# A change to a kernel

A Trainium2 kernel in Tile for eight cores. Each change is traced through the code before it is run; then its result is given, and at the end why.

## The inputs

From the reference program:

~~~python
D_MODEL = 1024
BATCH = 1
SEQ = 256
DEPTH = 1
N_META = 16
CONV_W = D_MODEL // 2
CONV_GROUPS = 8
LRU_W = D_MODEL // 2
LRU_HEADS = 8
D_MIX = CONV_W + LRU_W
D_IN = 2 * CONV_W + 2 * LRU_W
CONV_K = 31
LRU_CONV_K = 4
RG_C = 8.0
N_EXPERTS = 32
TOP_K = 4
D_EXPERT = D_MODEL
SWIGLU_ALPHA = 1.702
SWIGLU_LIMIT = 7.0
NORM_EPS = 1e-6
LN_EPS = 1e-5
kernel_name = "hymba_conformer_rglru_moe_block"
_drawn_inputs = setup_float32
def setup_float32(seed: int = 0) -> dict:
    key = jax.random.key(0)
    ks = jax.random.split(key, 24)
    f32 = jnp.float32
    L = DEPTH
    nrm = lambda k, shape, fan_in: jax.random.normal(k, shape, f32) * (fan_in ** -0.5)
    small = lambda k, shape, s=0.02: jax.random.normal(k, shape, f32) * s
    blk = LRU_W // LRU_HEADS
    u = jax.random.uniform(ks[14], (L, LRU_W), f32, 0.9, 0.999)
    a0 = u ** (1.0 / RG_C)
    lam = jnp.log(a0) - jnp.log1p(-a0)
    return {
        "x": jax.random.normal(ks[0], (BATCH, SEQ, D_MODEL), f32),
        "meta_tokens": jax.random.normal(ks[1], (N_META, D_MODEL), f32),
        "g_mix": 1.0 + small(ks[2], (L, D_MODEL)),
        "w_in": nrm(ks[3], (L, D_MODEL, D_IN), D_MODEL),
        "conv_dw_w": nrm(ks[4], (L, CONV_K, CONV_W), CONV_K),
        "conv_dw_b": small(ks[5], (L, CONV_W)),
        "conv_ln_g": 1.0 + small(ks[6], (L, CONV_W)),
        "conv_ln_b": small(ks[7], (L, CONV_W)),
        "lru_conv_w": nrm(ks[8], (L, LRU_CONV_K, LRU_W), LRU_CONV_K),
        "lru_conv_b": small(ks[9], (L, LRU_W)),
        "lru_wa": nrm(ks[10], (L, LRU_HEADS, blk, blk), blk),
        "lru_ba": small(ks[11], (L, LRU_W)),
        "lru_wx": nrm(ks[12], (L, LRU_HEADS, blk, blk), blk),
        "lru_bx": small(ks[13], (L, LRU_W)),
        "lru_lambda": lam,
        "w_out": nrm(ks[15], (L, D_MIX, D_MODEL), D_MIX),
        "g_ffn": 1.0 + small(ks[16], (L, D_MODEL)),
        "w_router": nrm(ks[17], (L, D_MODEL, N_EXPERTS), D_MODEL),
        "b_router": small(ks[18], (L, N_EXPERTS), 0.01),
        "w_gate_up": nrm(ks[19], (L, N_EXPERTS, D_MODEL, 2 * D_EXPERT), D_MODEL),
        "b_gate_up": small(ks[20], (L, N_EXPERTS, 2 * D_EXPERT)),
        "w_down": nrm(ks[21], (L, N_EXPERTS, D_EXPERT, D_MODEL), D_EXPERT),
        "b_down": small(ks[22], (L, N_EXPERTS, D_MODEL)),
        "g_final": 1.0 + small(ks[23], (D_MODEL,)),
    }
def setup_float32(seed=0):
    import zlib
    import numpy as np
    out = dict(_drawn_inputs(seed))
    spreads = {}
    factors = {'lru_ba': 14.985, 'lru_bx': 10.75, 'b_gate_up': 5.563, 'b_down': 6.398, 'g_final': 8.45}
    for name, (base, spread) in spreads.items():
        noise = np.random.default_rng([zlib.crc32(name.encode()), seed]).standard_normal(out[name].shape)
        drawn = base * np.exp(spread * noise) if base else spread * noise
        out[name] = __import__('jax').numpy.asarray(drawn.astype(out[name].dtype))
    for name, factor in factors.items():
        out[name] = (out[name] * factor).astype(out[name].dtype)
    return out
def setup_inputs():
    return {k: jnp.asarray(v).astype(jnp.bfloat16) for k, v in setup_float32(0).items()}
~~~

## The kernel

This version passes the check below.

~~~python
import concourse.bass as bass
import concourse.tile as tile
from concourse import mybir
A = ("core_a", "core_b", "hbm")
F32 = mybir.dt.float32
BF = mybir.dt.bfloat16
OP = mybir.AluOpType
AF = mybir.ActivationFunctionType
GROUPS = [list(range(8))]
T = 272
NM = 16
C = 64
EXTRA = 256 - C
def input_shard_spec():
    return {
        "conv_dw_w": (None, None, A),
        "conv_dw_b": (None, A),
        "conv_ln_g": (None, A),
        "conv_ln_b": (None, A),
        "lru_conv_w": (None, None, A),
        "lru_conv_b": (None, A),
        "lru_wa": (None, A, None, None),
        "lru_ba": (None, A),
        "lru_wx": (None, A, None, None),
        "lru_bx": (None, A),
        "lru_lambda": (None, A),
        "w_out": (None, None, A),
        "w_router": (None, A, None),
        "w_gate_up": (None, A, None, None),
        "b_gate_up": (None, A, None),
        "w_down": (None, A, None, None),
        "b_down": (None, A, None),
    }
class K:
    pass
def kernel(tc, ins, outs):
    nc = tc.nc
    with (
        tc.sbuf_pool(name="const", bufs=1) as cp,
        tc.sbuf_pool(name="w", bufs=30) as wp,
        tc.psum_pool(name="ps", bufs=8) as pp,
    ):
        body(tc, nc, ins, outs, cp, wp, pp)
def body(tc, nc, ins, outs, cp, wp, pp):
    V, S, G, PE, SP = nc.vector, nc.scalar, nc.gpsimd, nc.tensor, nc.sync
    def sb(name, shape, dt, tag=None):
        return cp.tile(shape, dt, name=name, tag=tag or name)
    def ps(name, shape, dt=F32):
        return pp.tile(shape, dt, name=name, tag="ps")
    pid = SP.partition_id()
    pid_v = V.partition_id()
    warm = sb("warm", [128, 512], BF)
    V.memset(warm[:, 0:128], 1.0)
    V.memset(warm[:, 128:512], 1.0)
    onesf = sb("onesf", [128, 128], F32)
    V.memset(onesf[:], 1.0)
    ones = warm[:, 0:128]
    ident = sb("ident", [128, 128], BF)
    G.affine_select(out=ident[:], in_=ones, pattern=[[-1, 128]], compare_op=OP.is_equal,
                    fill=0.0, base=0, channel_multiplier=1)
    identf = sb("identf", [128, 128], F32)
    G.affine_select(out=identf[:], in_=onesf[:], pattern=[[-1, 128]], compare_op=OP.is_equal,
                    fill=0.0, base=0, channel_multiplier=1)
    ssq = sb("ssq", [128, 3], F32)
    V.memset(ssq[:], 1.0)
    nh = sb("nh", [128, 7], F32)
    V.memset(nh[:, 0:6], -0.5)
    V.memset(nh[:, 6:7], 0.5)
    eps = sb("eps", [128, 1], F32)
    V.memset(eps[:], 1e-6)
    sm = sb("sm", [128, 18], F32)
    V.memset(sm[:, 16:17], 0.0)
    S.activation(sm[:, 17:18], sm[:, 16:17], AF.Tanh)
    def warmup(n):
        wps = ps("wps", [128, 512])
        for _ in range(n):
            PE.matmul(wps[:], lhsT=ones, rhs=warm[:], start=True, stop=True)
    pcb = sb("pcb", [128, 4], BF)
    for n, lo, c in (("lru_lambda", 64, 0), ("lru_conv_b", 64, 1), ("conv_ln_g", 0, 2), ("conv_ln_b", 0, 3), ("lru_ba", 64, 2), ("lru_bx", 64, 3)):
        G.dma_start(out=pcb[lo:lo + 64, c:c + 1], in_=ins[n][0:1, :].rearrange("a c -> c a"))
    lamb = pcb[64:128, 0:1]
    warmup(9)
    xm = sb("xm", [NM, 1024], BF)
    xt = sb("xt", [128, 2, 1024], BF, "t4a")
    x0 = ins["x"][0]
    for i in range(2):
        SP.dma_start(out=xt[:, i, :], in_=x0[i * 128:(i + 1) * 128, :])
    gro = sb("gro", [16, 128], BF)
    SP.dma_start(out=xm[:], in_=ins["meta_tokens"][:, :])
    SP.dma_start(out=gro[0:8, :], in_=ins["g_mix"][0].rearrange("(k p) -> k p", p=128))
    win = sb("win", [128, 8, 2, 128], BF, "t4b")
    w_in = ins["w_in"][0]
    for half, lo, base in ((0, 0, 0), (1, 0, 512), (0, 64, 1024), (1, 64, 1536)):
        SP.dma_start(
            out=win[:, :, half, lo:lo + 64],
            in_=w_in[:, bass.ds(pid * 64 + base, 64)].rearrange("(k p) c -> p k c", p=128),
        )
    wgu = ins["w_gate_up"][0]
    wdn = ins["w_down"][0]
    wt = {}
    wlast = {}
    flight = []
    def stream(key, src, shape=(128, 2048), view=None):
        t = wp.tile([128, 2048], BF, name="w", tag="w")
        dst = t[:] if view is None else view(t)
        bi = SP.dma_start(out=dst, in_=src)
        if len(flight) >= 3:
            tc.add_manual_dep(bi.ins, flight[-3].ins.name,
                              mybir.DependencyInfo(mybir.DependencyClass.Sync, mybir.DependencyReason.DATA),
                              reason="bounded weight queue")
        flight.append(bi)
        wt[key] = t
    def gu(e, k):
        stream(("g", e, k), wgu[e, k * 128:(k + 1) * 128, :])
    vr = sb("vr", [35, 128], BF)
    for n, r, c in (("conv_dw_w", 0, 31), ("lru_conv_w", 31, 4)):
        SP.dma_start(out=vr[r:r + c, :].rearrange("r (u c) -> r u c", u=2), in_=ins[n][0].unsqueeze(1).to_broadcast([c, 2, 64]))
    cdb = sb("cdb", [1, 64], BF)
    SP.dma_start(out=cdb[:], in_=ins["conv_dw_b"][0:1, :])
    for k in range(3):
        gu(0, k)
    wax = sb("wax", [128, 2, 64], BF)
    for q, n in enumerate(("lru_wa", "lru_wx")):
        SP.dma_start(out=wax[64:128, q, :], in_=ins[n][0, 0])
    wo = sb("wo", [128, 8, 128], BF)
    for hh in range(2):
        SP.dma_start(
            out=wo[hh * 64:hh * 64 + 64, :, :],
            in_=ins["w_out"][0, hh * 512:(hh + 1) * 512, :].rearrange("(r p) c -> p r c", p=64),
        )
    for k in range(3, 6):
        gu(0, k)
    for e in range(4):
        for k in range(8):
            if (e, k) >= (0, 6):
                gu(e, k)
    for b in range(4):
        for e in range(4):
            src = wdn[e, :, b * 256:(b + 1) * 256].rearrange("(f p) n -> p f n", p=128)
            if (b, e) == (3, 3):
                for f0, f1 in ((0, 4), (4, 7), (7, 8)):
                    stream(("d", e, b, f0), src[:, f0:f1, :],
                           view=lambda t: t[:, 0:(f1 - f0) * 256].rearrange("p (f n) -> p f n", f=f1 - f0))
                    for f in range(f0, f1):
                        wlast[f] = wt["d", e, b, f0][:, (f - f0) * 256:(f - f0 + 1) * 256]
            else:
                stream(("d", e, b), src, view=lambda t: t[:].rearrange("p (f n) -> p f n", f=8))
    gmp = ps("gmp", [128, 8])
    PE.matmul(gmp[:], lhsT=gro[0:8, :], rhs=ident[0:8, 0:8], start=True, stop=True)
    gmf = sb("gmf", [128, 8], F32)
    S.activation(gmf[:], gmp[:], AF.Copy)
    H = slice(64, 128)
    lam = lamb
    S.activation(sm[H, 0:1], lam, AF.Abs)
    S.activation(sm[H, 1:2], sm[H, 0:1], AF.Exp, scale=-1.0)
    G.tensor_scalar(out=sm[H, 2:3], in0=sm[H, 1:2], scalar1=1.0, scalar2=None, op0=OP.add)
    S.activation(sm[H, 3:4], sm[H, 2:3], AF.Ln)
    G.tensor_scalar(out=sm[H, 4:5], in0=sm[H, 2:3], scalar1=1.0, scalar2=None, op0=OP.subtract)
    G.tensor_scalar(out=sm[H, 5:6], in0=sm[H, 4:5], scalar1=1e-30, scalar2=None, op0=OP.max)
    V.reciprocal(sm[H, 5:6], sm[H, 5:6])
    G.tensor_tensor(out=sm[H, 5:6], in0=sm[H, 5:6], in1=sm[H, 1:2], op=OP.mult)
    G.tensor_tensor(out=sm[H, 5:6], in0=sm[H, 5:6], in1=sm[H, 3:4], op=OP.mult)
    G.tensor_scalar(out=sm[H, 6:7], in0=sm[H, 4:5], scalar1=0.0, scalar2=None, op0=OP.is_equal)
    G.tensor_tensor(out=sm[H, 6:7], in0=sm[H, 6:7], in1=sm[H, 1:2], op=OP.mult)
    G.tensor_tensor(out=sm[H, 5:6], in0=sm[H, 5:6], in1=sm[H, 6:7], op=OP.add)
    G.tensor_scalar(out=sm[H, 7:8], in0=lam, scalar1=-1.0, scalar2=0.0, op0=OP.mult, op1=OP.max)
    G.tensor_tensor(out=sm[H, 5:6], in0=sm[H, 5:6], in1=sm[H, 7:8], op=OP.add)
    G.tensor_scalar(out=sm[H, 8:9], in0=sm[H, 5:6], scalar1=-4.0, scalar2=None, op0=OP.mult)
    G.tensor_scalar(out=sm[H, 9:10], in0=sm[H, 5:6], scalar1=4.0, scalar2=None, op0=OP.mult)
    junk = sb("junk", [128, 1024], BF)
    xmj = sb("xmj", [128, 1024], BF, "dg")
    V.scalar_tensor_tensor(out=xmj[:], in0=xt[:, 0, :], scalar=1.0, in1=xt[:, 0, :], op0=OP.mult, op1=OP.mult, accum_out=ssq[:, 0:1])
    S.activation(junk[:], xt[:, 1, :], AF.Square, accum_out=ssq[:, 1:2])
    V.scalar_tensor_tensor(out=xmj[0:NM, :], in0=xm[:], scalar=1.0, in1=xm[:], op0=OP.mult, op1=OP.mult, accum_out=ssq[0:NM, 2:3])
    rst = sb("rst", [128, 3], F32)
    V.tensor_scalar(out=rst[:], in0=ssq[:], scalar1=1.0 / 1024, scalar2=1e-6, op0=OP.mult, op1=OP.add)
    G.tensor_tensor(out=rst[:], in0=rst[:], in1=nh[:, 0:3], op=OP.pow)
    Lo = slice(0, 64)
    identh = sb("identh", [128, 64], F32)
    V.tensor_scalar(out=identh[0:64, :], in0=identf[0:64, 0:64], scalar1=0.5, scalar2=None, op0=OP.mult)
    V.tensor_scalar(out=identh[64:128, :], in0=identf[64:128, 64:128], scalar1=0.5, scalar2=None, op0=OP.mult)
    xhl = sb("xhl", [128, 2, 8, T], BF, "t8")
    xh, xl = xhl[:, 0, :, :], xhl[:, 1, :, :]
    pz = [ps("pz0", [128, T]), ps("pz1", [128, T])]
    def zstep(k):
        for q, xx in enumerate((xh, xl)):
            for h in (1, 0):
                PE.matmul(pz[h][:], lhsT=win[:, k, h, :], rhs=xx[:, k, :], start=(k == 0 and q == 0), stop=(k == 7 and q == 1))
    for k in range(8):
        tp = ps("tp", [128, T], BF)
        PE.transpose(tp[:, 0:NM], xm[:, k * 128:(k + 1) * 128], ident[0:NM, 0:NM])
        for i in range(2):
            PE.transpose(tp[:, NM + i * 128:NM + (i + 1) * 128], xt[:, i, k * 128:(k + 1) * 128], ident[:])
        S.activation(xh[:, k, :], tp[:], AF.Copy, scale=gmf[:, k:k + 1])
        V.scalar_tensor_tensor(out=xl[:, k, :], in0=tp[:], scalar=gmf[:, k:k + 1], in1=xh[:, k, :],
                               op0=OP.mult, op1=OP.subtract)
        if k == 3:
            pvp = ps("pvp", [128, 35])
            PE.matmul(pvp[:], lhsT=vr[:], rhs=ident[0:35, 0:35], start=True, stop=True)
            pv = sb("pv", [128, 35], F32)
            S.activation(pv[:], pvp[:], AF.Copy)
            dg = sb("dg", [128, 31, 64], BF)
            for eng, j0, j1 in ((G, 0, 14), (V, 14, 23), (V, 23, 31)):
                eng.tensor_tensor(
                    out=dg[:, j0:j1, :],
                    in0=identh[:].unsqueeze(1).to_broadcast([128, j1 - j0, 64]),
                    in1=pv[:, j0:j1].unsqueeze(2).to_broadcast([128, j1 - j0, 64]),
                    op=OP.mult,
                )
            G.tensor_scalar(out=sm[H, 10:12], in0=pcb[H, 2:4], scalar1=0.5, scalar2=None, op0=OP.mult)
            G.tensor_scalar(out=sm[Lo, 12:14], in0=pcb[Lo, 2:4], scalar1=0.5, scalar2=None, op0=OP.mult)
            G.tensor_copy(sm[H, 16:17], pcb[H, 1:2])
        if k >= 3:
            zstep(k - 3)
    G.dma_start(out=gro[8:16, :], in_=ins["g_ffn"][0].rearrange("(k p) -> k p", p=128))
    wr = sb("wr", [128, 32], BF)
    G.dma_start(out=wr[:], in_=ins["w_router"][0])
    brt = sb("brt", [1, 32], BF)
    G.dma_start(out=brt[:], in_=ins["b_router"][0:1, :])
    bgu = sb("bgu", [8, 4, 256], BF)
    G.dma_start(out=bgu[:], in_=ins["b_gate_up"][0].rearrange("e (t n) -> t e n", t=8))
    bd = sb("bd", [4, 1024], BF)
    G.dma_start(out=bd[:], in_=ins["b_down"][0])
    gfin = sb("gfin", [128, 256], BF)
    gv = ins["g_final"][:].rearrange("(b n) -> b n", b=4)
    for b in range(4):
        G.dma_start(out=gfin[b * 32:(b + 1) * 32, :], in_=gv[b:b + 1, :].to_broadcast([32, 256]))
    trif = sb("trif", [128, 128], F32, "tf")
    G.affine_select(out=trif[:], in_=onesf[:], pattern=[[1, 128]], compare_op=OP.is_gt,
                    fill=0.0, base=0, channel_multiplier=-1)
    tri = sb("tri", [128, 128], BF)
    G.tensor_copy(tri[:], trif[:])
    blk = sb("blk", [128, 128], F32)
    id32 = sb("id32", [128, 32], F32)
    G.tensor_copy(id32[0:32, :], identf[0:32, 0:32])
    for u in range(1, 4):
        G.tensor_copy(id32[u * 32:u * 32 + 32, :], identf[u * 32:u * 32 + 32, u * 32:u * 32 + 32])
    G.tensor_copy(blk[:].rearrange("p (u v) -> p u v", u=4), id32[:].unsqueeze(1).to_broadcast([128, 4, 32]))
    d8f = sb("d8f", [8, 8, C], F32, "tf")
    G.memset(d8f[:], 1.0)
    G.affine_select(out=d8f[:], in_=d8f[:], pattern=[[-1, 8], [0, C]], compare_op=OP.is_equal,
                    fill=0.0, base=0, channel_multiplier=1)
    d8 = sb("d8", [8, 8 * C], BF)
    G.tensor_copy(d8[:], d8f[:].rearrange("p a b -> p (a b)"))
    iot = sb("iot", [128, C], BF)
    G.iota(iot[:], pattern=[[1, C]], base=0, channel_multiplier=0, allow_small_or_imprecise_dtypes=True)
    zw = sb("zw", [128, 256], BF)
    G.memset(zw[:], 0.0)
    zf = sb("zf", [128, 16], F32)
    V.tensor_reduce(out=zf[:], in_=identf[:].rearrange("p (u v) -> p v u", v=16), axis=mybir.AxisListType.X, op=OP.add)
    V.tensor_copy(zw[:, 128:144], zf[:])
    e0 = sb("e0", [128, 8], F32)
    G.memset(e0[:], 0.0)
    G.memset(e0[:, 0:1], 1.0)
    rbp = ps("rbp", [128, T])
    dr = sb("dr", [128, 3, 128], F32)
    for i in range(3):
        n = 128 if i < 2 else NM
        V.tensor_scalar(out=dr[0:n, i, 0:n], in0=identf[0:n, 0:n], scalar1=rst[0:n, i:i + 1], scalar2=None, op0=OP.mult)
        dst = rbp[:, NM + i * 128:NM + (i + 1) * 128] if i < 2 else rbp[:, 0:NM]
        PE.matmul(dst, lhsT=onesf[0:n, :], rhs=dr[0:n, i, 0:n], start=True, stop=True)
    rb = sb("rb", [128, T], F32)
    V.tensor_copy(rb[:], rbp[:])
    for k in range(5, 8):
        zstep(k)
    za = sb("za", [128, 3 + T], F32)
    V.memset(za[:, 0:3], 0.0)
    zb = sb("zb", [128, T], F32)
    V.tensor_tensor(out=zb[:], in0=pz[1][:], in1=rb[:], op=OP.mult)
    V.tensor_tensor(out=za[:, 3:], in0=pz[0][:], in1=rb[:], op=OP.mult)
    th = sb("th", [64, T], F32)
    S.activation(th[:], zb[Lo, :], AF.Tanh, scale=0.5)
    uc = sb("uc", [64, T], F32)
    V.scalar_tensor_tensor(out=uc[:], in0=th[:], scalar=1.0, in1=za[Lo, 3:], op0=OP.add, op1=OP.mult)
    uhl = sb("uhl", [128, 14 + T], BF)
    V.memset(uhl[:, 0:14], 0.0)
    V.tensor_copy(uhl[Lo, 14:], uc[:])
    V.tensor_tensor(out=uhl[H, 14:], in0=uc[:], in1=uhl[Lo, 14:], op=OP.subtract)
    cv = [ps("cv0", [128, 64]), ps("cv1", [128, 64])]
    for i in range(2):
        PE.matmul(cv[i][:], lhsT=ones[0:1, :], rhs=cdb[:], start=True, stop=False)
        for j in range(31):
            PE.matmul(cv[i][:], lhsT=uhl[:, 128 * i + j:128 * i + j + 128], rhs=dg[:, j, :], start=False, stop=(j == 30))
    st = sb("st", [128, 2, 6], F32)
    for i in range(2):
        V.bn_stats(st[:, i, :], cv[i][:])
    sta = sb("sta", [128, 8, 12], F32)
    with tc.collective(replica_groups=GROUPS, shared_outs=[sta[:]], sems=1) as cc:
        inc = cc.remote_dma_broadcast_einops(sta[:], st[:].rearrange("p a b -> p (a b)"), remote_sem=cc.sems[0], repeat="R p f -> S p R f")
        cc.wait_inc(cc.sems[0], inc, acquire=[sta[:]])
    g1 = sb("g1", [128, T], F32)
    S.activation(g1[H, :], zb[H, :], AF.Square)
    V.tensor_scalar(out=g1[H, :], in0=g1[H, :], scalar1=0.044715, scalar2=1.0, op0=OP.mult, op1=OP.add)
    V.tensor_tensor(out=g1[H, :], in0=g1[H, :], in1=zb[H, :], op=OP.mult)
    S.activation(g1[H, :], g1[H, :], AF.Tanh, scale=0.7978845608028654)
    V.scalar_tensor_tensor(out=g1[H, :], in0=g1[H, :], scalar=1.0, in1=zb[H, :], op0=OP.add, op1=OP.mult)
    lf = sb("lf", [128, T], F32)
    V.tensor_scalar(out=lf[H, :], in0=za[H, 0:T], scalar1=pv[H, 31:32], scalar2=sm[H, 16:17], op0=OP.mult, op1=OP.add)
    for j in range(1, 4):
        V.scalar_tensor_tensor(out=lf[H, :], in0=za[H, j:j + T], scalar=pv[H, 31 + j:32 + j], in1=lf[H, :], op0=OP.mult, op1=OP.add)
    lhl = sb("lhl", [128, 2, T], BF)
    V.tensor_copy(lhl[H, 0, :], lf[H, :])
    V.tensor_tensor(out=lhl[H, 1, :], in0=lf[H, :], in1=lhl[H, 0, :], op=OP.subtract)
    pg = [ps("pg0", [128, T]), ps("pg1", [128, T])]
    for q in range(2):
        for v in range(2):
            PE.matmul(pg[q][H, :], lhsT=wax[H, q, :], rhs=lhl[H, v, :], start=(v == 0), stop=(v == 1))
    tr_ = sb("tr_", [128, T], F32, "th")
    ti_ = sb("ti_", [128, T], F32, "uc")
    S.activation(tr_[H, :], pg[0][H, :], AF.Tanh, scale=0.5, bias=sm[H, 10:11])
    S.activation(ti_[H, :], pg[1][H, :], AF.Tanh, scale=0.5, bias=sm[H, 11:12])
    aa = sb("aa", [128, T], F32, "rb")
    S.activation(aa[H, :], tr_[H, :], AF.Exp, scale=sm[H, 8:9], bias=sm[H, 8:9])
    tl = sb("tl", [128, T], F32)
    S.activation(tl[H, :], tr_[H, :], AF.Tanh, scale=sm[H, 9:10], bias=sm[H, 9:10])
    a2 = sb("a2", [128, T], F32)
    V.tensor_tensor(out=a2[H, :], in0=aa[H, :], in1=aa[H, :], op=OP.mult)
    V.scalar_tensor_tensor(out=a2[H, :], in0=a2[H, :], scalar=1.0, in1=tl[H, :], op0=OP.add, op1=OP.mult)
    V.memset(a2[H, 0:1], 1.0)
    S.activation(a2[H, :], a2[H, :], AF.Sqrt)
    mv = sb("mv", [128, 2, 2], F32)
    lr = sb("lr", [128, 2], F32)
    for i in range(2):
        V.bn_aggr(mv[:, i, :], sta[:, :, i * 6:(i + 1) * 6])
    V.tensor_scalar(out=lr[:], in0=mv[:, :, 1], scalar1=1e-5, scalar2=None, op0=OP.add)
    G.tensor_tensor(out=lr[:], in0=lr[:], in1=nh[:, 0:2], op=OP.pow)
    xn = sb("xn", [128, 2, 64], F32)
    xnp = ps("xnp", [64, 256])
    for i in range(2):
        xn_i = V.tensor_scalar(out=xn[:, i, :], in0=cv[i][:], scalar1=mv[:, i, 0:1], scalar2=lr[:, i:i + 1], op0=OP.subtract, op1=OP.mult)
        PE.transpose(xnp[:, i * 128:(i + 1) * 128], xn[:, i, :], identf[:])
    mix = sb("mix", [128, 2, 256], BF)
    st_ = sb("st_", [64, 256], F32)
    sv_ = sb("sv_", [64, 256], F32)
    S.activation(st_[:], xnp[:], AF.Tanh, scale=sm[Lo, 12:13], bias=sm[Lo, 13:14])
    V.tensor_scalar(out=sv_[:], in0=xnp[:], scalar1=sm[Lo, 12:13], scalar2=sm[Lo, 13:14], op0=OP.mult, op1=OP.add)
    V.scalar_tensor_tensor(out=sv_[:], in0=st_[:], scalar=1.0, in1=sv_[:], op0=OP.add, op1=OP.mult)
    V.tensor_copy(mix[Lo, 0, :], sv_[:])
    V.tensor_tensor(out=mix[Lo, 1, :], in0=sv_[:], in1=mix[Lo, 0, :], op=OP.subtract)
    V.scalar_tensor_tensor(out=ti_[H, :], in0=ti_[H, :], scalar=1.0, in1=lf[H, :], op0=OP.add, op1=OP.mult)
    scan_i = V.tensor_tensor(out=ti_[H, :], in0=ti_[H, :], in1=a2[H, :], op=OP.mult)
    tc.add_manual_dep(scan_i.ins, xn_i.ins.name, mybir.DependencyInfo(mybir.DependencyClass.NoSync, mybir.DependencyReason.DATA), reason="layer norm first")
    hs = sb("hs", [128, T], F32, "za")
    V.tensor_tensor_scan(hs[H, :], aa[H, :], ti_[H, :], initial=0.0, op0=OP.mult, op1=OP.add)
    V.scalar_tensor_tensor(out=hs[H, NM:], in0=hs[H, NM:], scalar=0.25, in1=g1[H, NM:], op0=OP.mult, op1=OP.mult)
    V.tensor_copy(mix[H, 0, :], hs[H, NM:])
    V.tensor_tensor(out=mix[H, 1, :], in0=hs[H, NM:], in1=mix[H, 0, :], op=OP.subtract)
    ev = sb("ev", [128, 8, 512], BF, "t8")
    with tc.collective(replica_groups=GROUPS, shared_outs=[ev[:]], sems=1) as cc:
        inc = cc.remote_dma_broadcast_einops(ev[:], mix[:].rearrange("p a b -> p (a b)"), remote_sem=cc.sems[0], repeat="R p f -> S p R f")
        cc.wait_inc(cc.sems[0], inc, acquire=[ev[:]])
    is0 = sb("is0", [128, 1], F32)
    V.tensor_copy(is0[:], e0[:, bass.ds(pid_v, 1)])
    gfp = ps("gfp", [128, 16])
    PE.matmul(gfp[:], lhsT=gro[:], rhs=ident[0:16, 0:16], start=True, stop=True)
    gff = sb("gff", [128, 8], F32)
    V.tensor_copy(gff[:], gfp[:, 8:16])
    V.tensor_copy(sm[:, 14:15], gff[:, bass.ds(pid_v, 1)])
    wrg = sb("wrg", [128, 32], F32)
    V.tensor_scalar(out=wrg[:], in0=wr[:], scalar1=sm[:, 14:15], scalar2=None, op0=OP.mult)
    bdb = sb("bdb", [128, 2, 1024], BF)
    for pr in range(2):
        for b in range(2):
            bp = ps("bp", [128, 512])
            PE.matmul(bp[:], lhsT=d8[0:4, pr * 128:(pr + 1) * 128], rhs=bd[:, b * 512:(b + 1) * 512], start=True, stop=True)
            S.activation(bdb[:, pr, b * 512:(b + 1) * 512], bp[:], AF.Copy)
    brp = ps("brp", [128, 32])
    PE.matmul(brp[:], lhsT=ones[0:1, :], rhs=brt[:], start=True, stop=True)
    brb = sb("brb", [128, 32], F32)
    V.tensor_copy(brb[:], brp[:])
    xs = sb("xs", [128, 2, 128], BF)
    V.tensor_copy(xs[:], xt[:, :, bass.ds(pid_v * 128, 128)])
    warmup(20)
    hTp = ps("hTp", [128, 256])
    for i in range(2):
        PE.matmul(hTp[:, i * 128:(i + 1) * 128], lhsT=xs[:, i, :], rhs=ident[:], start=(i == 0), stop=False, skip_group_check=True)
    for r in range(8):
        for q in range(2):
            PE.matmul(hTp[:], lhsT=wo[:, r, :], rhs=ev[:, r, q * 256:(q + 1) * 256], start=False, stop=(r == 7 and q == 1), skip_group_check=True)
    hT = sb("hT", [128, 2, 128], F32)
    hTv = hTp[:].rearrange("p (S i a) -> p i S a", i=2, a=16)
    S.activation(hT[:, 0, :].rearrange("p (S a) -> p S a", a=16), hTv[:, 0], AF.Copy)
    V.tensor_copy(hT[:, 1, :].rearrange("p (S a) -> p S a", a=16), hTv[:, 1])
    pk = sb("pk", [128, 66], F32)
    hb = sb("hb", [128, 256], BF)
    lgp = ps("lgp", [128, 64])
    for i in range(2):
        hp = ps("hp", [128, 128])
        PE.transpose(hp[:], hT[:, i, :], identf[:])
        S.activation(junk[:, 0:128], hp[:], AF.Square, accum_out=pk[:, 64 + i:65 + i])
        V.tensor_copy(hb[:, i * 128:(i + 1) * 128], hp[:])
    for i in range(2):
        PE.matmul(lgp[:, i * 32:(i + 1) * 32], lhsT=hT[:, i, :], rhs=wrg[:], start=True, stop=True)
    V.tensor_copy(pk[:, 0:64], lgp[:])
    epk = sb("epk", [128, 8, 66], F32, "xm")
    hall = sb("hall", [128, 8, 256], BF, "t4b")
    with tc.collective(replica_groups=GROUPS, shared_outs=[epk[:], hall[:]], sems=2) as cc:
        inc0 = cc.remote_dma_broadcast_einops(epk[:], pk[:], remote_sem=cc.sems[0], repeat="R p f -> S p R f")
        inc1 = cc.remote_dma_broadcast_einops(hall[:], hb[:], remote_sem=cc.sems[1], repeat="R p f -> S p R f")
        cc.wait_inc(cc.sems[0], inc0, acquire=[epk[:]])
        lgs = sb("lgs", [128, 2], F32)
        V.tensor_reduce(out=lgs[:], in_=epk[:, :, 64:66].rearrange("p r f -> p f r"), axis=mybir.AxisListType.X, op=OP.add)
        rr = sb("rr", [128, 2], F32)
        V.tensor_scalar(out=rr[:], in0=lgs[:], scalar1=1.0 / 1024, scalar2=1e-6, op0=OP.mult, op1=OP.add)
        G.tensor_tensor(out=rr[:], in0=rr[:], in1=nh[:, 0:2], op=OP.pow)
        cc.wait_inc(cc.sems[1], inc1, acquire=[hall[:]])
    lg = sb("lg", [128, 64], F32)
    V.tensor_reduce(out=lg[:], in_=epk[:, :, 0:64].rearrange("p r f -> p f r"), axis=mybir.AxisListType.X, op=OP.add)
    m8 = sb("m8", [128, 2, 8], F32)
    rm = sb("rm", [128, 2, 32], F32)
    ex = sb("ex", [128, 2, 32], F32)
    gt = sb("gt", [128, 2, 32], F32)
    gs = sb("gs", [128, 2], F32)
    nm = sb("nm", [128, 2], F32)
    for i in range(2):
        L = lg[:, i * 32:(i + 1) * 32]
        V.scalar_tensor_tensor(out=L, in0=L, scalar=rr[:, i:i + 1], in1=brb[:], op0=OP.mult, op1=OP.add)
        V.max(m8[:, i, :], L)
        V.tensor_scalar(out=nm[:, i:i + 1], in0=m8[:, i, 0:1], scalar1=-1.0, scalar2=None, op0=OP.mult)
        S.activation(ex[:, i, :], L, AF.Exp, bias=nm[:, i:i + 1])
        V.memset(m8[:, i, 4:8], 3.0e38)
        V.match_replace(out=rm[:, i, :], in_to_replace=m8[:, i, :], in_values=L, imm_value=-3.0e38)
        V.tensor_tensor(out=rm[:, i, :], in0=rm[:, i, :], in1=L, op=OP.not_equal)
        V.tensor_tensor(out=ex[:, i, :], in0=ex[:, i, :], in1=rm[:, i, :], op=OP.mult)
        V.tensor_reduce(out=gs[:, i:i + 1], in_=ex[:, i, :], axis=mybir.AxisListType.X, op=OP.add)
    V.reciprocal(gs[:], gs[:])
    msk = sb("msk", [128, 2, 4], BF)
    gat = sb("gat", [128, 2, 4], F32)
    for i in range(2):
        V.tensor_copy(msk[:, i, :], rm[:, i, bass.ds(pid_v * 4, 4)])
        V.tensor_scalar(out=gat[:, i, :], in0=ex[:, i, bass.ds(pid_v * 4, 4)], scalar1=gs[:, i:i + 1], scalar2=None, op0=OP.mult)
    posp = ps("posp", [128, 12])
    PE.matmul(posp[:, 0:4], lhsT=tri[:], rhs=msk[:, 0, :], start=True, stop=True, skip_group_check=True)
    PE.matmul(posp[:, 4:8], lhsT=ones[:], rhs=msk[:, 0, :], start=True, stop=False, skip_group_check=True)
    PE.matmul(posp[:, 4:8], lhsT=tri[:], rhs=msk[:, 1, :], start=False, stop=True, skip_group_check=True)
    pos = sb("pos", [128, 8], BF)
    posf = sb("posf", [128, 8], F32)
    V.tensor_scalar(out=posf[:], in0=msk[:].rearrange("p a b -> p (a b)"), scalar1=-1000.0, scalar2=1000.0, op0=OP.mult, op1=OP.add)
    V.tensor_tensor(out=pos[:], in0=posf[:], in1=posp[:, 0:8], op=OP.add)
    eq = sb("eq", [128, 2, 4 * C], BF)
    sel = sb("sel", [128, 2, 4 * C], BF)
    sg = sb("sg", [128, 2, 4 * C], BF)
    for i in range(2):
        V.tensor_tensor(out=eq[:, i, :].rearrange("p (e s) -> p e s", e=4), in0=iot[:].unsqueeze(1).to_broadcast([128, 4, C]),
                        in1=pos[:, i * 4:i * 4 + 4].unsqueeze(2).to_broadcast([128, 4, C]), op=OP.is_equal)
        V.tensor_scalar(out=sel[:, i, :], in0=eq[:, i, :], scalar1=rr[:, i:i + 1], scalar2=None, op0=OP.mult)
    xg = sb("xg", [128, 8, 4 * C], BF, "t4a")
    for k in range(8):
        gp = ps("gp", [128, 4 * C])
        for i in range(2):
            PE.matmul(gp[:], lhsT=hall[:, k, i * 128:(i + 1) * 128], rhs=sel[:, i, :], start=(i == 0), stop=(i == 1))
        if k % 2:
            S.activation(xg[:, k, :], gp[:], AF.Copy, scale=gff[:, k:k + 1])
        else:
            V.tensor_scalar(out=xg[:, k, :], in0=gp[:], scalar1=gff[:, k:k + 1], scalar2=None, op0=OP.mult)
    PE.matmul(posp[:, 8:12], lhsT=ones[:], rhs=msk[:, 0, :], start=True, stop=False, skip_group_check=True)
    PE.matmul(posp[:, 8:12], lhsT=ones[:], rhs=msk[:, 1, :], start=False, stop=True, skip_group_check=True)
    cnt = sb("cnt", [128, 1], mybir.dt.int32)
    V.tensor_reduce(out=cnt[:], in_=posp[:, 8:12], axis=mybir.AxisListType.X, op=OP.max)
    gat_b = sb("gat_b", [128, 2, 4], BF)
    V.tensor_copy(gat_b[:], gat[:])
    for i in range(2):
        G.tensor_tensor(out=sg[:, i, :].rearrange("p (e s) -> p e s", e=4), in0=eq[:, i, :].rearrange("p (e s) -> p e s", e=4),
                        in1=gat_b[:, i, :].unsqueeze(2).to_broadcast([128, 4, C]), op=OP.mult)
    sgT = sb("sgT", [128, 2, 256], BF)
    for pr in range(2):
        for i in range(2):
            tp2 = ps("tp2", [128, 128], BF)
            PE.transpose(tp2[:], sg[:, i, pr * 128:(pr + 1) * 128], ident[:])
            S.activation(sgT[:, pr, i * 128:(i + 1) * 128], tp2[:], AF.Copy)
    hbase = sb("hbase", [128, 8, 256], BF, "t8")
    for r in range(4):
        S.activation(hbase[:, 2 * r:2 * r + 2, :], hall[:, 2 * r:2 * r + 2, :], AF.Copy, scale=is0[:])
    n_max = nc.values_load(cnt[0:1, 0:1], min_val=0, max_val=256)
    with tc.If(n_max > C):
        overflow(tc, nc, sb, ps, ident, d8, pos, rr, gat_b, hall, gff, hbase, bgu, bd, wgu, wdn)
    act = [sb(f"act{e}", [128, 8 * C], BF) for e in range(4)]
    for e in range(4):
        pgl = [ps("pgl", [128, 8 * C]), ps("pln", [128, 8 * C])]
        for q in range(2):
            PE.matmul(pgl[q][:], lhsT=bgu[:, e, :].rearrange("t (f two) -> t f two", two=2)[:, :, q], rhs=d8[:], start=True, stop=False, skip_group_check=True)
        for k in range(8):
            w = wt["g", e, k][:].rearrange("p (t f two) -> p t f two", t=8, two=2)
            for q in range(2):
                for t in range(8):
                    PE.matmul(pgl[q][:, t * C:(t + 1) * C], lhsT=w[:, t, :, q], rhs=xg[:, k, e * C:(e + 1) * C],
                              start=False, stop=(k == 7), skip_group_check=True)
        gg = cp.tile([128, 8 * C], BF, name="gg", tag="gg", bufs=2)
        ll = cp.tile([128, 8 * C], BF, name="ll", tag="ll", bufs=2)
        tt = cp.tile([128, 8 * C], BF, name="tt", tag="tt", bufs=2)
        V.tensor_scalar(out=gg[:], in0=pgl[0][:], scalar1=7.0, scalar2=0.5, op0=OP.min, op1=OP.mult)
        S.activation(tt[:], gg[:], AF.Tanh, scale=1.702)
        V.tensor_scalar(out=ll[:], in0=pgl[1][:], scalar1=7.0, scalar2=-7.0, op0=OP.min, op1=OP.max)
        V.scalar_tensor_tensor(out=gg[:], in0=ll[:], scalar=1.0, in1=gg[:], op0=OP.add, op1=OP.mult)
        V.scalar_tensor_tensor(out=act[e][:], in0=tt[:], scalar=1.0, in1=gg[:], op0=OP.add, op1=OP.mult)
    S.activation(sm[:, 15:16], act[3][:, 0:1], AF.Abs)
    S.activation(sm[:, 15:16], sm[:, 15:16], AF.Sqrt)
    NB = 4
    W = 1024 // NB
    rcv = sb("rcv", [128, NB, 2, W], BF, "dg")
    fin = sb("fin", [128, 8, W], BF, "t4a")
    ob = sb("ob", [128, W], BF)
    with tc.collective(replica_groups=GROUPS, shared_outs=[rcv[:], fin[:]], sems=2 * NB) as cc:
        for b in range(NB):
            yb = cp.tile([128, 2, W], BF, name="yb", tag="yb", bufs=NB)
            y = [ps("y0", [128, W]), ps("y1", [128, W])]
            last = b == NB - 1
            hres = [hbase[:, 2 * b:2 * b + 2, i * 128:(i + 1) * 128] for i in range(2)]
            if last:
                for i in range(2):
                    PE.matmul(y[i][:], lhsT=ident[:], rhs=hres[i], start=True, stop=False)
            for pr in range(2):
                dp = ps("dp", [128, W])
                order = [(f, u) for u in range(2) for f in range(8)] if last and pr == 1 else [(f, u) for f in range(8) for u in range(2)]
                for f, u in order:
                    e = 2 * pr + u
                    if ("d", e, b) in wt:
                        w = wt["d", e, b][:, f * W:(f + 1) * W]
                    else:
                        w = wlast[f]
                    PE.matmul(dp[u * 64:u * 64 + 64, :], lhsT=act[e][:, f * C:(f + 1) * C], rhs=w, start=(f == 0), stop=(f == 7))
                od = cp.tile([128, W], BF, name="od", tag="od", bufs=2)
                V.tensor_tensor(out=od[:], in0=dp[:], in1=bdb[:, pr, b * W:(b + 1) * W], op=OP.add)
                for i in range(2):
                    PE.matmul(y[i][:], lhsT=sgT[:, pr, i * 128:(i + 1) * 128], rhs=od[:], start=(pr == 0 and not last), stop=(pr == 1))
            if last:
                V.tensor_copy(yb[:, 0, :], y[0][:])
                S.activation(yb[:, 1, :], y[1][:], AF.Copy)
            else:
                for i in range(2):
                    V.tensor_tensor(out=yb[:, i, :].rearrange("p (u c) -> p u c", u=2), in0=y[i][:].rearrange("p (u c) -> p u c", u=2), in1=hres[i], op=OP.add)
            inc = cc.remote_dma_broadcast_einops(rcv[:, b], yb[:], remote_sem=cc.sems[b], rearrange="R (S a) i n -> S (R a) i n", sizes={"a": 16})
            cc.wait_inc(cc.sems[b], inc, acquire=[rcv[:, b]])
        yr = ps("yr", [128, W])
        for b in range(NB):
            for i in range(2):
                o = 128 - (b * 32 + i * 16)
                PE.matmul(yr[:], lhsT=zw[:, o:o + 128], rhs=rcv[:, b, i, :], start=(b == 0 and i == 0), stop=(b == NB - 1 and i == 1))
        fs = sb("fs", [128, 1], F32)
        S.activation(junk[:, 0:W], yr[:], AF.Square, accum_out=fs[:])
        fp = ps("fp", [128, 1])
        PE.matmul(fp[:], lhsT=blk[:], rhs=fs[:], start=True, stop=True)
        fr = sb("fr", [128, 1], F32)
        yg = sb("yg", [128, W], F32)
        V.tensor_tensor(out=yg[:], in0=yr[:], in1=gfin[:], op=OP.mult)
        S.activation(fr[:], fp[:], AF.Sqrt, scale=1.0 / 1024, bias=eps[:])
        V.reciprocal(fr[:], fr[:])
        V.tensor_scalar(out=ob[:], in0=yg[:], scalar1=fr[:], scalar2=None, op0=OP.mult)
        for b in range(NB):
            P = slice(b * 32, (b + 1) * 32)
            inc = cc.remote_dma_broadcast_einops(fin[P], ob[P, :], remote_sem=cc.sems[NB + b], repeat="R p f -> S p R f")
            cc.wait_inc(cc.sems[NB + b], inc, acquire=[fin[P]])
    o = outs[0][0].rearrange("(S q) (b n) -> b q S n", S=8, b=NB)
    for b in range(NB):
        (SP if b % 2 else S).dma_start(out=o[b], in_=fin[b * 32:(b + 1) * 32, :, :])
def overflow(tc, nc, sb, ps, ident, d8, pos, rr, gat_b, hall, gff, hbase, bgu, bd, wgu, wdn):
    V, S, G, PE = nc.vector, nc.scalar, nc.gpsimd, nc.tensor
    N = EXTRA
    parts = [(m, min(128, N - m)) for m in range(0, N, 128)]
    iof = sb("iof", [128, N], BF, "zb")
    eqo = sb("eqo", [128, 2, N], BF, "a2")
    slo = sb("slo", [128, 2, N], BF, "tl")
    sgo = sb("sgo", [128, 2, N], BF, "lf")
    xgo = sb("xgo", [128, 8, N], BF, "wo")
    sgt = sb("sgt", [128, len(parts), 256], BF, "g1")
    aco = sb("aco", [128, 8, N], BF, "tf")
    pe = sb("pe", [128, 2, 2], BF, "pe")
    gg = sb("ogg", [128, N], BF, "st_")
    ll = sb("oll", [128, N], BF, "sv_")
    tt = sb("ott", [128, N], BF, "mix")
    dx = sb("dx", [128, 3, 256], BF, "dr")
    bg1, dt, od = dx[0:8, 0, :], dx[0:8, 1, 0:N], dx[:, 2, :]
    db = sb("db", [4, 384], BF, "db")
    de, bd1 = db[:, 0:128], db[:, 128:384]
    bank = [ps(f"o{i}", [128, 512]) for i in range(4)]
    w = sb("wfo", [128, 8, 256], BF, "dg")
    G.iota(iof[:], pattern=[[1, N]], base=C, channel_multiplier=0, allow_small_or_imprecise_dtypes=True)
    pos2 = pos[:].rearrange("p (i e) -> p i e", i=2)
    with tc.For_i(0, 4) as e:
        V.tensor_copy(pe[:, :, 0:1], pos2[:, :, bass.ds(e, 1)])
        V.tensor_copy(pe[:, :, 1:2], gat_b[:, :, bass.ds(e, 1)])
        V.tensor_copy(bg1, bgu[:, bass.ds(e, 1), :].rearrange("t o n -> t (o n)"))
        V.tensor_copy(de.rearrange("t (u s) -> t u s", s=64), d8[0:4, bass.ds(e * C, 64)].unsqueeze(1).to_broadcast([4, 2, 64]))
        for i in range(2):
            V.tensor_tensor(out=eqo[:, i, :], in0=iof[:], in1=pe[:, i, 0:1].to_broadcast([128, N]), op=OP.is_equal)
            V.tensor_scalar(out=slo[:, i, :], in0=eqo[:, i, :], scalar1=rr[:, i:i + 1], scalar2=None, op0=OP.mult)
            V.tensor_tensor(out=sgo[:, i, :], in0=eqo[:, i, :], in1=pe[:, i, 1:2].to_broadcast([128, N]), op=OP.mult)
        for k in range(8):
            gp = bank[k % 4][:, 0:N]
            for i in range(2):
                PE.matmul(gp, lhsT=hall[:, k, i * 128:(i + 1) * 128], rhs=slo[:, i, :], start=(i == 0), stop=(i == 1))
            V.tensor_scalar(out=xgo[:, k, :], in0=gp, scalar1=gff[:, k:k + 1], scalar2=None, op0=OP.mult)
        for j, (m, n) in enumerate(parts):
            tp = bank[j]
            for i in range(2):
                PE.matmul(tp[0:n, i * 128:(i + 1) * 128], lhsT=sgo[:, i, m:m + n], rhs=ident[:], start=True, stop=True)
            V.tensor_copy(sgt[0:n, j, :], tp[0:n, 0:256])
        with tc.For_i(0, 8) as t:
            G.dma_start(out=w[:], in_=wgu[bass.ds(e, 1), :, bass.ds(t * 256, 256)].rearrange("o (k p) n -> p (o k) n", p=128))
            V.tensor_copy(dt.rearrange("t (u s) -> t u s", s=64), d8[:, bass.ds(t * C, 64)].unsqueeze(1).to_broadcast([8, N // 64, 64]))
            pgl = [bank[0][:, 0:N], bank[1][:, 0:N]]
            for q in range(2):
                PE.matmul(pgl[q], lhsT=bg1.rearrange("t (f two) -> t f two", two=2)[:, :, q], rhs=dt, start=True, stop=False)
                for k in range(8):
                    PE.matmul(pgl[q], lhsT=w[:, k, :].rearrange("p (f two) -> p f two", two=2)[:, :, q], rhs=xgo[:, k, :], start=False, stop=(k == 7))
            V.tensor_scalar(out=gg[:], in0=pgl[0], scalar1=7.0, scalar2=0.5, op0=OP.min, op1=OP.mult)
            S.activation(tt[:], gg[:], AF.Tanh, scale=1.702)
            V.tensor_scalar(out=ll[:], in0=pgl[1], scalar1=7.0, scalar2=-7.0, op0=OP.min, op1=OP.max)
            V.scalar_tensor_tensor(out=gg[:], in0=ll[:], scalar=1.0, in1=gg[:], op0=OP.add, op1=OP.mult)
            V.scalar_tensor_tensor(out=aco[:, bass.ds(t, 1), :].rearrange("p o n -> p (o n)"), in0=tt[:], scalar=1.0, in1=gg[:], op0=OP.add, op1=OP.mult)
        with tc.For_i(0, 4) as b:
            G.dma_start(out=w[:], in_=wdn[bass.ds(e, 1), :, bass.ds(b * 256, 256)].rearrange("o (f p) n -> p (o f) n", p=128))
            V.tensor_copy(bd1, bd[:, bass.ds(b * 256, 256)])
            y = [bank[0][:, 0:256], bank[1][:, 0:256]]
            for j, (m, n) in enumerate(parts):
                dp = bank[2 + j][:, 0:256]
                PE.matmul(dp[0:n, :], lhsT=de[:, 0:n], rhs=bd1, start=True, stop=False)
                for f in range(8):
                    PE.matmul(dp[0:n, :], lhsT=aco[:, f, m:m + n], rhs=w[:, f, :], start=False, stop=(f == 7))
                V.tensor_copy(od[0:n, :], dp[0:n, :])
                for i in range(2):
                    PE.matmul(y[i], lhsT=sgt[0:n, j, i * 128:(i + 1) * 128], rhs=od[0:n, :], start=(j == 0), stop=(j == len(parts) - 1))
            for i in range(2):
                h = hbase[:, bass.ds(2 * b, 2), i * 128:(i + 1) * 128]
                V.tensor_tensor(out=h, in0=h, in1=y[i].rearrange("p (u c) -> p u c", u=2), op=OP.add)
~~~

## The check

Each version is built for the chip and then run in the instruction-level simulator with its race detector on. The run must end, and the outputs must be finite and agree with the reference within bounds. A version can fail by a data race, a semaphore race, a deadlock, NaN or inf, wrong values, a read of memory that it has not written, or a refusal by the build. The simulator fills memory that was never written with NaN and refuses most reads of bytes that still belong to an earlier tile. Tile gives a tile its slot at its first write; tiles of one tag take their slots in the order in which the code first writes them, while other ready work may be reordered; a deadlock over slots is found when the kernel is built.

## Change 1, to the kernel above

~~~diff
--- before.py
+++ after.py
@@ -47,6 +47,14 @@
         return cp.tile(shape, dt, name=name, tag=tag or name)
     def ps(name, shape, dt=F32):
         return pp.tile(shape, dt, name=name, tag="ps")
+    xm = sb("xm", [NM, 1024], BF)
+    xt = sb("xt", [128, 2, 1024], BF, "t4a")
+    x0 = ins["x"][0]
+    gro = sb("gro", [16, 128], BF)
+    for i in range(2):
+        S.dma_start(out=xt[:, i, :], in_=x0[i * 128:(i + 1) * 128, :])
+    S.dma_start(out=xm[:], in_=ins["meta_tokens"][:, :])
+    S.dma_start(out=gro[0:8, :], in_=ins["g_mix"][0].rearrange("(k p) -> k p", p=128))
     pid = SP.partition_id()
     pid_v = V.partition_id()
     warm = sb("warm", [128, 512], BF)
@@ -80,14 +88,6 @@
         G.dma_start(out=pcb[lo:lo + 64, c:c + 1], in_=ins[n][0:1, :].rearrange("a c -> c a"))
     lamb = pcb[64:128, 0:1]
     warmup(9)
-    xm = sb("xm", [NM, 1024], BF)
-    xt = sb("xt", [128, 2, 1024], BF, "t4a")
-    x0 = ins["x"][0]
-    for i in range(2):
-        SP.dma_start(out=xt[:, i, :], in_=x0[i * 128:(i + 1) * 128, :])
-    gro = sb("gro", [16, 128], BF)
-    SP.dma_start(out=xm[:], in_=ins["meta_tokens"][:, :])
-    SP.dma_start(out=gro[0:8, :], in_=ins["g_mix"][0].rearrange("(k p) -> k p", p=128))
     win = sb("win", [128, 8, 2, 128], BF, "t4b")
     w_in = ins["w_in"][0]
     for half, lo, base in ((0, 0, 0), (1, 0, 512), (0, 64, 1024), (1, 64, 1536)):
@@ -149,33 +149,8 @@
     PE.matmul(gmp[:], lhsT=gro[0:8, :], rhs=ident[0:8, 0:8], start=True, stop=True)
     gmf = sb("gmf", [128, 8], F32)
     S.activation(gmf[:], gmp[:], AF.Copy)
+    Lo = slice(0, 64)
     H = slice(64, 128)
-    lam = lamb
-    S.activation(sm[H, 0:1], lam, AF.Abs)
-    S.activation(sm[H, 1:2], sm[H, 0:1], AF.Exp, scale=-1.0)
-    G.tensor_scalar(out=sm[H, 2:3], in0=sm[H, 1:2], scalar1=1.0, scalar2=None, op0=OP.add)
-    S.activation(sm[H, 3:4], sm[H, 2:3], AF.Ln)
-    G.tensor_scalar(out=sm[H, 4:5], in0=sm[H, 2:3], scalar1=1.0, scalar2=None, op0=OP.subtract)
-    G.tensor_scalar(out=sm[H, 5:6], in0=sm[H, 4:5], scalar1=1e-30, scalar2=None, op0=OP.max)
-    V.reciprocal(sm[H, 5:6], sm[H, 5:6])
-    G.tensor_tensor(out=sm[H, 5:6], in0=sm[H, 5:6], in1=sm[H, 1:2], op=OP.mult)
-    G.tensor_tensor(out=sm[H, 5:6], in0=sm[H, 5:6], in1=sm[H, 3:4], op=OP.mult)
-    G.tensor_scalar(out=sm[H, 6:7], in0=sm[H, 4:5], scalar1=0.0, scalar2=None, op0=OP.is_equal)
-    G.tensor_tensor(out=sm[H, 6:7], in0=sm[H, 6:7], in1=sm[H, 1:2], op=OP.mult)
-    G.tensor_tensor(out=sm[H, 5:6], in0=sm[H, 5:6], in1=sm[H, 6:7], op=OP.add)
-    G.tensor_scalar(out=sm[H, 7:8], in0=lam, scalar1=-1.0, scalar2=0.0, op0=OP.mult, op1=OP.max)
-    G.tensor_tensor(out=sm[H, 5:6], in0=sm[H, 5:6], in1=sm[H, 7:8], op=OP.add)
-    G.tensor_scalar(out=sm[H, 8:9], in0=sm[H, 5:6], scalar1=-4.0, scalar2=None, op0=OP.mult)
-    G.tensor_scalar(out=sm[H, 9:10], in0=sm[H, 5:6], scalar1=4.0, scalar2=None, op0=OP.mult)
-    junk = sb("junk", [128, 1024], BF)
-    xmj = sb("xmj", [128, 1024], BF, "dg")
-    V.scalar_tensor_tensor(out=xmj[:], in0=xt[:, 0, :], scalar=1.0, in1=xt[:, 0, :], op0=OP.mult, op1=OP.mult, accum_out=ssq[:, 0:1])
-    S.activation(junk[:], xt[:, 1, :], AF.Square, accum_out=ssq[:, 1:2])
-    V.scalar_tensor_tensor(out=xmj[0:NM, :], in0=xm[:], scalar=1.0, in1=xm[:], op0=OP.mult, op1=OP.mult, accum_out=ssq[0:NM, 2:3])
-    rst = sb("rst", [128, 3], F32)
-    V.tensor_scalar(out=rst[:], in0=ssq[:], scalar1=1.0 / 1024, scalar2=1e-6, op0=OP.mult, op1=OP.add)
-    G.tensor_tensor(out=rst[:], in0=rst[:], in1=nh[:, 0:3], op=OP.pow)
-    Lo = slice(0, 64)
     identh = sb("identh", [128, 64], F32)
     V.tensor_scalar(out=identh[0:64, :], in0=identf[0:64, 0:64], scalar1=0.5, scalar2=None, op0=OP.mult)
     V.tensor_scalar(out=identh[64:128, :], in0=identf[64:128, 64:128], scalar1=0.5, scalar2=None, op0=OP.mult)
@@ -212,6 +187,31 @@
             G.tensor_copy(sm[H, 16:17], pcb[H, 1:2])
         if k >= 3:
             zstep(k - 3)
+    junk = sb("junk", [128, 1024], BF)
+    xmj = sb("xmj", [128, 1024], BF, "tf")
+    V.scalar_tensor_tensor(out=xmj[:], in0=xt[:, 0, :], scalar=1.0, in1=xt[:, 0, :], op0=OP.mult, op1=OP.mult, accum_out=ssq[:, 0:1])
+    S.activation(junk[:], xt[:, 1, :], AF.Square, accum_out=ssq[:, 1:2])
+    V.scalar_tensor_tensor(out=xmj[0:NM, :], in0=xm[:], scalar=1.0, in1=xm[:], op0=OP.mult, op1=OP.mult, accum_out=ssq[0:NM, 2:3])
+    rst = sb("rst", [128, 3], F32)
+    V.tensor_scalar(out=rst[:], in0=ssq[:], scalar1=1.0 / 1024, scalar2=1e-6, op0=OP.mult, op1=OP.add)
+    G.tensor_tensor(out=rst[:], in0=rst[:], in1=nh[:, 0:3], op=OP.pow)
+    lam = lamb
+    S.activation(sm[H, 0:1], lam, AF.Abs)
+    S.activation(sm[H, 1:2], sm[H, 0:1], AF.Exp, scale=-1.0)
+    G.tensor_scalar(out=sm[H, 2:3], in0=sm[H, 1:2], scalar1=1.0, scalar2=None, op0=OP.add)
+    S.activation(sm[H, 3:4], sm[H, 2:3], AF.Ln)
+    G.tensor_scalar(out=sm[H, 4:5], in0=sm[H, 2:3], scalar1=1.0, scalar2=None, op0=OP.subtract)
+    G.tensor_scalar(out=sm[H, 5:6], in0=sm[H, 4:5], scalar1=1e-30, scalar2=None, op0=OP.max)
+    V.reciprocal(sm[H, 5:6], sm[H, 5:6])
+    G.tensor_tensor(out=sm[H, 5:6], in0=sm[H, 5:6], in1=sm[H, 1:2], op=OP.mult)
+    G.tensor_tensor(out=sm[H, 5:6], in0=sm[H, 5:6], in1=sm[H, 3:4], op=OP.mult)
+    G.tensor_scalar(out=sm[H, 6:7], in0=sm[H, 4:5], scalar1=0.0, scalar2=None, op0=OP.is_equal)
+    G.tensor_tensor(out=sm[H, 6:7], in0=sm[H, 6:7], in1=sm[H, 1:2], op=OP.mult)
+    G.tensor_tensor(out=sm[H, 5:6], in0=sm[H, 5:6], in1=sm[H, 6:7], op=OP.add)
+    G.tensor_scalar(out=sm[H, 7:8], in0=lam, scalar1=-1.0, scalar2=0.0, op0=OP.mult, op1=OP.max)
+    G.tensor_tensor(out=sm[H, 5:6], in0=sm[H, 5:6], in1=sm[H, 7:8], op=OP.add)
+    G.tensor_scalar(out=sm[H, 8:9], in0=sm[H, 5:6], scalar1=-4.0, scalar2=None, op0=OP.mult)
+    G.tensor_scalar(out=sm[H, 9:10], in0=sm[H, 5:6], scalar1=4.0, scalar2=None, op0=OP.mult)
     G.dma_start(out=gro[8:16, :], in_=ins["g_ffn"][0].rearrange("(k p) -> k p", p=128))
     wr = sb("wr", [128, 32], BF)
     G.dma_start(out=wr[:], in_=ins["w_router"][0])
~~~

### Trace

1. Hunks in diff order.
 - Hunk 1 adds `xm`, `xt` (tag `t4a`), `x0` and `gro` straight after `ps`, with four `S.dma_start` loads.
 - Hunk 2 deletes those tiles and their four `SP.dma_start` loads after `warmup(9)`.
 - Hunk 3 moves `Lo` up beside `H`, and removes from before the transpose loop the lambda chain (`sm[H, 0:10]`), `junk`, `xmj` (tag `dg`), the squares into `ssq`, and `rst`.
 - Hunk 4 puts these after the k loop, squares first and lambda second, with `xmj` now on tag `tf`.

2. New issuing engine. Are the four loads legal on the Activation queue? `xt[:, i, :]` takes [128,1024] bf16, `xm` takes [16,1024] and `gro[0:8, :]` takes [8,128]. No load casts, accumulates or transposes in the DMA. The Trainium skill's DMA page puts plain DMAs from SP or ACT on hardware descriptor generation alike. The `g_mix` view is contiguous along p. At most 128 row descriptors arise, far below the per-engine limit.

3. Who orders the consumers against the new queue? Readers are `PE.transpose(tp[:, 0:NM], xm...)`, the `xt` transposes, the `gmp` matmul on `gro[0:8, :]`, the squares, the `xs` copy and the `gfp` matmul. Each names the same tile the DMA wrote, so the framework derives a semaphore wait on that DMA. Moving from SP to ACT leaves that wait in place. `gro[8:16, :]` is still written by `G.dma_start` before `gfp` reads all 16 rows.

4. Does anything depend on the SP position? The weight queue bound uses `flight[-3]`, and `flight` holds only DMAs issued in `stream`. The first `gu(0, 0)` sees an empty list, the fourth depends on the first, and the last on the one three earlier: unchanged. `pid` is still read before `win` uses it.

5. Slot order of `t4a`, `xm` and `gro`. `t4a` first writes run `xt`, `xg`, `fin`, as before; the last `xt` read is `xs`, ahead of `xg`. `xm` is followed by `epk`, whose collective comes long after the square of `xm` and the transposes. No cycle appears.

6. Tag `dg`, with `xmj` gone: `dg`, then `w` in `overflow`, then `rcv`. `dg` is fully written by three pieces, 0–14, 14–23, 23–31, before the conv matmuls. It no longer waits on the squares.

7. Tag `tf`: order is now `xmj`, `trif`, `d8f`, `aco`. Could `trif` take the slot while `xmj` is live? `xmj` is first written by the `xt[:, 0, :]` square, after the loop; its last access is the `xmj[0:NM, :]` square. `trif` is printed after both, so its write waits on the Vector release, and those Vector operations need only `xt` and `xm`. Vector needs nothing from `trif` there, so no circular wait. Bytes per partition: `xmj` 2048, `trif` 512, `d8f` 2048, `aco` 8·192·2 = 3072. The slot maximum stays 3072, and `dg` keeps at least 4096 from `w`.

8. Names and values needed inside the loop. At k = 0 it uses `gmf`, `xm`, `xt`, `ident`; at k = 3 `pcb`, `identh`, `pv`, `H`, `Lo`. `Lo` is defined above `identh`. Neither `rst` nor `sm[H, 0:10]` is read in the loop. At k = 7 `zstep(4)` reads `win` and `xhl` only. `rst` is first read in the `dr` loop, after its new place; `sm[H, 8:10]` in `aa` and `tl`; `junk` in the hp squares.

9. Uninitialised bytes in the statistics? `ssq` is memset to 1.0 before, so rows 16–127 of column 2 stay finite; `nh` is memset too. The lambda chain reads `pcb[64:128, 0:1]`, filled by the `lru_lambda` DMA, and keeps its internal order: column 1 before 2, 2 before 3 and 4, 5 through 9 last.

10. Interaction in `sm`: the k = 3 writes go to columns 10:12, 12:14 and 16:17, disjoint from 0:10. Column 16 is read by the early Tanh before that, an order kept by dependence tracking.

11. PSUM. No `ps` tile is moved, so first writes still run `wps`, `gmp`, `pz`/`tp`, `pvp`, `rbp`. Could the delayed squares hold a bank? They touch SBUF only. `rbp` waits on `rst`, while earlier `tp` tiles are freed by ACT and Vector evacuations independent of it.

12. Weighing: the riskiest new access is `xmj` on the shared `tf` slot, closed by its finishing before `trif` in code order with no larger size. Every moved value is still produced before its first read. The forecast is a pass.

Verdict before the run: it passes the check (chance of passing: 94 in 100).

### Result

The version passed the check.

## Why change 1 passed

A near version deadlocked:

~~~text
concourse.bass_interp.DeadlockException: Deadlock detected!
Tile xmj_356 (needed by I-357, InstTensorScalarPtr from kernel.py::192) is waiting for a slot of tag 'dg' of pool 'const' (bufs=1); all of that tag's slots are held by dg_304.
Tile w_226 (needed by I-227, InstDMACopy from kernel.py::106) is waiting for a slot of tag 'w' (without tag= or offset=, a tile's tag is its name) of pool 'w' (bufs=30); all of that tag's slots are held by w_160, w_162, w_164, w_172, w_174, w_176, w_178, w_180, w_182, w_184, w_186, w_188, w_190, w_192, w_194, w_196, w_198, w_200, w_202, w_204, w_206, w_208, w_210, w_212, w_214, w_216, w_218, w_220, w_222, w_224.
[cut]
~~~

From that version to this one:

~~~diff
--- before.py
+++ after.py
@@ -189,5 +189,5 @@
             zstep(k - 3)
     junk = sb("junk", [128, 1024], BF)
-    xmj = sb("xmj", [128, 1024], BF, "dg")
+    xmj = sb("xmj", [128, 1024], BF, "tf")
     V.scalar_tensor_tensor(out=xmj[:], in0=xt[:, 0, :], scalar=1.0, in1=xt[:, 0, :], op0=OP.mult, op1=OP.mult, accum_out=ssq[:, 0:1])
     S.activation(junk[:], xt[:, 1, :], AF.Square, accum_out=ssq[:, 1:2])
~~~

The place that could most easily have broken is the slot that the moved `xmj` takes. Pool `const` has `bufs=1`, so the tiles of one tag, where they are given no `bufs=` of their own, follow one another in the single slot in the order of their first writes.

After the move, `xmj` is first written behind the k loop, and so behind the writes of `dg` at `k == 3`. In the near version `xmj` kept tag `dg`. The message says that `xmj_356` waits for tag `dg`, "all of that tag's slots are held by dg_304". `dg` stays live until its last read, `rhs=dg[:, j, :]` in the `cv` matmuls. Those need `uhl`, then `uc` and `za`, then `rb`, `rbp`, `dr`, `rst` and `ssq`, and the `ssq` square is the instruction that writes `xmj`. The wait closes on itself. The message names the blocked tile and the holder; the chain between them is read from the code. Its line for tag `w` is likely a consequence.

The line `xmj = sb("xmj", [128, 1024], BF, "tf")` removes the cycle. On `tf`, `xmj` comes first, its two Vector users need only `xt` and `xm`, and `trif`, `d8f` and `aco` follow.

On a chip. No chip run of this version is shown, and a pass in the simulator leaves that open.

The trace in hindsight. The forecast was right. Steps 6 and 7 decided it: `dg` "no longer waits on the squares", and on `tf` the squares need nothing from `trif`. Step 6 did not follow the opposite wait, squares on `dg`, which the near version's message shows; the tag change in this version excludes it.

Recounted in bytes per partition: `xmj` 1024·2 = 2048, `trif` 128·4 = 512, `d8f` 8·64·4 = 2048, `aco` 8·192·2 = 3072. `w` on `dg` is 8·256·2 = 4096, and `rcv` (4·2·256·2 = 4096) and `dg` itself (31·64·2 = 3968) do not exceed it. Three details of the trace are false, and none decided the verdict. Step 8 names the `dr` loop as the first read of `rst` and the hp squares as a read of `junk`, but the `OP.pow` line in the moved block already reads `rst`, and the hp squares write `junk`, which no line reads. Step 11 lists `pz` ahead of `pvp`, but `pz` is first written by `zstep(0)` at the end of `k == 3`, behind the `pvp` matmul. The pass settles the doubts over slot order in steps 5 and 7 and bank order in step 11. No step rested on left-out lines.

To carry over. When first writes of a tile move past those of another tile with the same tag in a one-slot pool, list the tag's new write order and check that the earlier tile's last reader does not depend on a result of the moved block.
